# A change to a kernel

A Trainium2 kernel in Tile. Each change is traced through the code before it is run; then its result is given, and at the end why.

## The inputs

From the reference program:

~~~python
D_MODEL = 2048
BATCH = 1
SEQ = 256
DEPTH = 2
DEC_BATCH = 8
DEC_SEQ = 8
PAST_LEN = 1024
PAGE_SIZE = 128
EPS = 1e-6
NEG = -1e30
N_EVEN = (DEPTH + 1) // 2
N_ODD = DEPTH // 2
D_CONV = D_MODEL // 2
CONV_W = 31
HEAD_DIM = 128
DIL_GROUPS = ((128, 1), (512, 4), (2048, 16))
N_DGROUPS = len(DIL_GROUPS)
HEADS_PER_GROUP = 4
D_ATT = N_DGROUPS * HEADS_PER_GROUP * HEAD_DIM
D_ATT_OUT = HEADS_PER_GROUP * HEAD_DIM
CHUNK = 128
D_GATE = D_MODEL
N_SG = 8
D_SG = D_GATE // N_SG
N_MEM = 256
MEM_HEADS = 4
MEM_HEAD_DIM = 128
D_MEMATT = MEM_HEADS * MEM_HEAD_DIM
D_FF = 4 * D_MODEL
kernel_name = 'hybrid_conv_dilated_gmlp_decoder_step'
~~~

The reference program's inputs, by name, type and shape:

~~~text
x_prompt: float32 [1, 256, 2048]
x_sample: float32 [8, 8, 2048]
mem_prompt: float32 [1, 256, 2048]
state_conv: float32 [1, 8, 30, 1024]
cache_k_w128: float32 [1, 8, 128, 4, 128]
cache_v_w128: float32 [1, 8, 128, 4, 128]
cache_k_w512: float32 [1, 8, 512, 4, 128]
cache_v_w512: float32 [1, 8, 512, 4, 128]
cache_k_w2048: float32 [1, 8, 1024, 4, 128]
cache_v_w2048: float32 [1, 8, 1024, 4, 128]
cache_mem_k: float32 [2, 8, 256, 4, 128]
cache_mem_v: float32 [2, 8, 256, 4, 128]
g_mix: float32 [2, 2048]
w_in_e: float32 [1, 2048, 6656]
conv_w: float32 [1, 31, 1024]
conv_b: float32 [1, 1024]
conv_ln_g: float32 [1, 1024]
conv_ln_b: float32 [1, 1024]
q_norm_e: float32 [1, 3, 128]
k_norm_e: float32 [1, 3, 128]
w_out_e: float32 [1, 1536, 2048]
w_in_o: float32 [1, 2048, 4096]
b_in_o: float32 [1, 4096]
v_ln_g: float32 [1, 2048]
v_ln_b: float32 [1, 2048]
w_s: float32 [1, 8, 128, 128]
b_s: float32 [1, 8, 128]
w_out_o: float32 [1, 2048, 2048]
g_xmem: float32 [2, 2048]
g_mem: float32 [2, 2048]
wq_mem: float32 [2, 2048, 512]
wk_mem: float32 [2, 2048, 512]
wv_mem: float32 [2, 2048, 512]
q_norm_mem: float32 [2, 128]
k_norm_mem: float32 [2, 128]
wo_mem: float32 [2, 512, 2048]
g_ffn: float32 [2, 2048]
w_ffn1: float32 [2, 2048, 8192]
w_ffn2: float32 [2, 8192, 2048]
~~~

## The kernel

This version passes the check below. Parts that the changes do not touch are left out, as marked.

~~~python
import concourse.bass as bass
from concourse import bass_isa, mybir
F32 = mybir.dt.float32
F32R = mybir.dt.float32r
BF16 = mybir.dt.bfloat16
AF = mybir.ActivationFunctionType
ALU = mybir.AluOpType
AX = mybir.AxisListType
PSUM = bass.MemoryType.PSUM
P = 128
T = 320
TP = 256
D = 2048
EPS = 1e-6
NEG = -1e30
QS = 128 ** -0.5
A_ORDER = ("C0 Q0 Q1 C1 Q2 C2 Q3 Q4 C3 Q5 C4 Q6 Q7 C5 Q8 C6 R0 C7 R1 R2 R3 R4 R5 R6 R7 R8").split()
def a_cols(name):
    n = int(name[1:])
    if name[0] == "C":
        return [n * P, 1024 + n * P]
    kind, g = divmod(n, 3)
    h0 = 0 if name[0] == "Q" else 2
    return [2048 + kind * 1536 + (g * 4 + h0 + e) * P for e in range(2)]
def stream_order():
    out = []
    def memkv(l, part):
        for k in range(0, 16, 2):
            out.append((part, l, [k, k + 1], None))
    def gemm(name, l, ks, cols):
        for i in range(0, len(ks), 4):
            out.append((name, l, ks[i:i + 4], cols))
    def pairs(name, l, ks, n, off=0):
        for p in range(n):
            gemm(name, l, ks, [off + 2 * p * P, off + (2 * p + 1) * P])
# ... lines 36 to 59 left out
CC = {}
def _cc():
    n = 0
    for nm, w in (("g_mix0", 16), ("g_mix1", 16), ("g_xmem0", 16), ("g_xmem1", 16), ("g_mem0", 16), ("g_mem1", 16),
                  ("g_ffn0", 16), ("g_ffn1", 16), ("conv_w", 8 * 31), ("conv_b", 8), ("ln_g", 8), ("ln_b", 8),
                  ("qn", 3), ("kn", 3), ("b_in", 32), ("vln_g", 16), ("vln_b", 16), ("qnm", 2), ("knm", 2),
                  ("ident", 128)):
        CC[nm] = (n, n + w)
        n += w
    return n
NG = 128
NCC = _cc()
SC = 128 + 512 + 512
SW = SC + 96
MW = SW + 384 + 768
def program(nc, tc, i, o):
    import itertools
    from contextlib import ExitStack
    uid = itertools.count()
    order = stream_order()
    NH = len(order)
    mm = nc.tensor.matmul
    act = nc.scalar.activation
    V = nc.vector
    es = ExitStack()
    base = es.enter_context(tc.tile_pool(name="base", bufs=1))
    wpool = es.enter_context(tc.tile_pool(name="wpool", bufs=3))
    pg = es.enter_context(tc.tile_pool(name="pg", bufs=2, space=PSUM))
    es.enter_context(tc.manual_schedule())
    def mk(pool, shape, tag, dt=F32, bufs=None):
        kw = {} if bufs is None else {"bufs": bufs}
        return pool.tile(list(shape), dt, tag=tag, name=f"{tag}_{next(uid)}", **kw)
    def bc(ap, n):
        return ap.unsqueeze(1).to_broadcast([ap.shape[0], n, ap.shape[-1]])
    RAW, LOOK = 4, 3
    st = {"dma": 0, "split": 0, "use": 0, "look": LOOK}
    raws, split = {}, {}
    def dma_to(n):
        while st["dma"] <= min(n, NH - 1):
            t = mk(wpool, [P, 1024], "raw", bufs=RAW)
            nc.sync.dma_start(out=t, in_=i["wall"][st["dma"]])
            raws[st["dma"]] = t
            st["dma"] += 1
    def split_to(n):
        while st["split"] <= min(n, NH - 1):
            h = st["split"]
            dma_to(h + RAW - 1)
            src = raws.pop(h)
            hi = mk(wpool, [P, 1024], "whi", F32R, LOOK + 1)
            lo = mk(wpool, [P, 1024], "wlo", F32R, LOOK + 1)
            nc.scalar.copy(out=hi, in_=src)
            V.tensor_sub(out=lo, in0=src, in1=hi.bitcast(F32))
            split[h] = (hi, lo)
            st["split"] += 1
    def take():
        n = st["use"]
        split_to(n + st["look"])
        split.pop(n - 1, None)
        st["use"] += 1
        return split[n]
    lanes = {}
    often = {"att", "prm", "pr", "sa", "x", "new"}
    def lane(name, gen):
        lanes.setdefault(name, []).append(gen)
    def step(name):
        q = lanes.get(name)
        while q:
            try:
                next(q[0])
                return True
            except StopIteration:
                q.pop(0)
        return False
    def mini():
        for name in list(lanes):
            if name in often:
                step(name)
    def pump():
        for name in ("evac", "conv", "evac", "conv"):
            step(name)
        for name in list(lanes):
            if name not in ("evac", "conv"):
                step(name)
    def pause(n):
        for _ in range(n):
            yield
    def drain(*names):
        n = 0
        while any(lanes.get(k) for k in names or list(lanes)):
            pump()
            n += 1
            assert n < 5000, {k: len(v) for k, v in lanes.items()}
    posts = []
    def flush():
        while posts:
            posts.pop(0)()
    def products(ps, acts, ks, nk):
# ... lines 157 to 159 left out
        for e, k in enumerate(ks):
# ... lines 161 to 167 left out
            if e == 1:
                mini()
    def gemm(acts, evac, nk=None, after=None):
        nk = nk or 2 * len(acts[0])
        ps = mk(pg, [P, 2, 512], "g")
        for k in range(0, nk, 4):
            products(ps, acts, range(k, k + 4), nk)
            if k + 4 == nk:
                evac(ps)
            if after:
                after(k // 4)
            pump()
    gain, cst = mk(base, [P, NG], "gain"), mk(base, [P, NCC - NG], "cst")
    ones = mk(base, [P, P], "ones")
    small = mk(base, [P, 3], "eps")
    epst = small[:, :1]
    nc.gpsimd.memset(ones, 1.0)
    nc.gpsimd.memset(epst, EPS)
    def cc(name, j=0):
        c = CC[name][0] + j
        return gain[:, c:c + 1] if c < NG else cst[:, c - NG:c - NG + 1]
    ident = cst[:, CC["ident"][0] - NG:]
    def across(dst, src):
        nc.gpsimd.partition_all_reduce(dst, src, P, bass_isa.ReduceOp.add)
    def newton(ps, n, s, a, beside=None, root=True):
        if root:
            act(out=s, in_=ps, func=AF.Abs_reciprocal_sqrt, bias=epst, scale=1.0 / n)
        act(out=a, in_=s, func=AF.Square)
        if beside:
            beside()
        V.scalar_tensor_tensor(out=a, in0=ps, scalar=n * EPS, in1=a, op0=ALU.add, op1=ALU.mult)
        V.tensor_scalar(out=a, in0=a, scalar1=-0.5 / n, scalar2=1.5, op0=ALU.mult, op1=ALU.add)
    def slot(pool, name, n):
        return ([mk(pool, [P, 2, T], f"{name}h{p}", F32R, 1) for p in range(n)],
                [mk(pool, [P, 2, T], f"{name}l{p}", F32R, 1) for p in range(n)])
    def split2(src, hi, lo):
        nc.scalar.copy(out=hi, in_=src)
        V.tensor_sub(out=lo, in0=src, in1=hi.bitcast(F32))
    def gsplit(src, g, hi, lo):
        act(out=hi, in_=src, func=AF.Copy, scale=g)
        V.scalar_tensor_tensor(out=lo, in0=src, scalar=g, in1=hi.bitcast(F32), op0=ALU.mult, op1=ALU.subtract)
    rcol = small[:, 1:3]
    mrow = []
    def memstat(new):
        piece = {}
        def load(q):
            if q < 8:
                piece[q] = new("mraw", [P, 2, TP], F32)
                nc.sync.dma_start(out=piece[q], in_=i["mem"][q])
        load(0)
        load(1)
        acc = new("macc", [P, 2, TP], F32)
        yield
        for q in range(8):
            yield
            sq = piece[q] if q else acc
            act(out=sq, in_=piece[q], func=AF.Square)
            if q:
                V.tensor_add(out=acc, in0=acc, in1=sq)
            load(q + 2)
        V.tensor_add(out=acc[:, 0, :], in0=acc[:, 0, :], in1=acc[:, 1, :])
        yield
        ps = mk(pa, [P, 512], "a")
        mm(out=ps[:, :TP], lhsT=ones, rhs=acc[:, 0, :], start=True, stop=True)
        s, r = new("mrs", [P, TP], F32), new("mr", [P, TP], F32)
        newton(ps[:, :TP], D, s, r)
        V.tensor_mul(out=r, in0=r, in1=s)
        mrow.append(r)
        t = acc.rearrange("p a (b c) -> p (a b) c", c=P)[:, :2, :]
        V.tensor_mul(out=t, in0=r.rearrange("p (b c) -> p b c", c=P), in1=bc(ident, 2))
        V.tensor_reduce(out=rcol, in_=t, axis=AX.X, op=ALU.add)
    def memkv(l, part, new, follow=None, deep=3):
        piece, hl = {}, {}
        def load(q):
            if q < 8:
                piece[q] = new("mraw", [P, 2, TP], F32)
                nc.sync.dma_start(out=piece[q], in_=i["mem"][q])
            elif follow and q == 8:
                follow[0]()
        def prep(k):
            q, e = divmod(k, 2)
            hl[k] = new("mhl", [P, 2, TP], F32R)
            gsplit(piece[q][:, e, :], cc(f"g_mem{l}", k), hl[k][:, 0, :], hl[k][:, 1, :])
            if e == 1:
                load(q + deep)
        def start():
            for q in range(deep):
                load(q)
        def ahead(n=4):
            while len(hl) < min(n, 16):
                prep(len(hl))
            if follow and n > 16:
                follow[1](n - 16)
        def body():
            g = mk(pg, [P, 2, 512], "g")
            for k in range(16):
                ahead(k + 5)
                if k % 2 == 0:
                    wh, wl = take()
                    flush()
                mh, ml = hl[k][:, 0, :], hl[k][:, 1, :]
                o0 = (k % 2) * 512
                if part == "K":
                    for h in range(4):
                        out = g[:, h // 2, (h % 2) * TP:(h % 2) * TP + TP]
                        w1, w2 = wh[:, o0 + h * P:o0 + h * P + P], wl[:, o0 + h * P:o0 + h * P + P]
                        mm(out=out, lhsT=w1, rhs=mh, start=(k == 0 and h % 2 == 0), stop=False, skip_group_check=True)
                        mm(out=out, lhsT=w1, rhs=ml, start=False, stop=False, skip_group_check=True)
                        mm(out=out, lhsT=w2, rhs=mh, start=False, stop=(k == 15 and h % 2 == 1), skip_group_check=True)
                else:
                    w1, w2 = wh[:, o0:o0 + 512], wl[:, o0:o0 + 512]
                    for c in range(2):
                        out = g[:, c, :]
                        m1, m2 = mh[:, c * P:c * P + P], ml[:, c * P:c * P + P]
                        mm(out=out, lhsT=m1, rhs=w1, start=(k == 0), stop=False)
                        mm(out=out, lhsT=m1, rhs=w2, start=False, stop=False)
                        mm(out=out, lhsT=m2, rhs=w1, start=False, stop=(k == 15))
                if k % 2:
                    pump()
                else:
                    mini()
            zs = []
            def scaled():
                for p in range(2):
                    z = new(f"mz{p}", [P, 2, TP], F32)
                    V.tensor_mul(out=z, in0=g[:, p, :].rearrange("p (a b) -> p a b", a=2), in1=bc(mrow[0], 2))
                    zs.append(z)
            if part == "K":
                scaled()
            if part == "V":
                for c in range(2):
                    vt = new(f"mv{c}", [P, 512], F32)
                    act(out=vt, in_=g[:, c, :], func=AF.Copy, scale=rcol[:, c:c + 1])
                    nc.gpsimd.dma_start(out=o["memv"][l, :, c, :], in_=vt)
            def finish():
                for p, z in enumerate(zs):
                    zf = z.rearrange("p a b -> p (a b)")
                    sq = new("mf0", [P, 512], F32)
                    act(out=sq, in_=zf, func=AF.Square)
                    yield
                    ps = mk(pa, [P, 512], "a")
                    mm(out=ps, lhsT=ones, rhs=sq, start=True, stop=True)
                    s, a = new("mf1", [P, 512], F32), new("mf2", [P, 512], F32)
                    newton(ps, P, s, a, lambda: V.scalar_tensor_tensor(
                        out=zf, in0=zf, scalar=cc("knm", l), in1=s, op0=ALU.mult, op1=ALU.mult))
                    out = new(f"mk{p}", [P, 512], F32) if l == 0 else zf
                    V.tensor_mul(out=out, in0=zf, in1=a)
                    nc.gpsimd.dma_start(out=o["memk"][l, p], in_=out)
            if part == "K":
                lane("fin", finish())
        return start, ahead, body
    X = slot(base, "X", 8)
    mb = mk(base, [P, MW], "mask", BF16)
    with tc.tile_pool(name="even", bufs=1) as ep, tc.tile_pool(name="pe", bufs=4, space=PSUM) as pa:
        KVR = 4
        act(out=mk(ep, [P, 1], "smx"), in_=epst, func=AF.Copy)
        nc.sync.dma_start(out=gain, in_=i["gain"])
        xt = [mk(ep, [P, 2, T], "kv", bufs=KVR) for _ in range(4)] + [mk(ep, [P, 2, T], f"y{c}") for c in (2, 3)] + \
             [mk(ep, [P, 2, T], "cbuf", bufs=2) for _ in range(2)]
        for p in range(8):
            nc.sync.dma_start(out=xt[p], in_=i["x"][:, 2 * p:2 * p + 2, :])
            if p % 2:
                dma_to(p // 2)
        nc.sync.dma_start(out=cst, in_=i["cst"])
        mst = []
        rr = []
        def prep_x(n):
            for p in (2 * n, 2 * n + 1):
                for e in range(2):
                    act(out=X[0][p][:, e, :], in_=xt[p][:, e, :], func=AF.Copy, scale=cc("g_mix0", 2 * p + e))
                for e in range(2):
                    V.scalar_tensor_tensor(out=X[1][p][:, e, :], in0=xt[p][:, e, :], scalar=cc("g_mix0", 2 * p + e),
                                           in1=X[0][p][:, e, :].bitcast(F32), op0=ALU.mult, op1=ALU.subtract)
        def sums():
            acc = mk(ep, [P, 2, T], "esq")
            for p in range(8):
                if p == 0:
                    act(out=acc, in_=xt[p], func=AF.Square)
                else:
                    sq = mk(ep, [P, 2, T], ("es", "ea")[p % 2])
                    act(out=sq, in_=xt[p], func=AF.Square)
                    V.tensor_add(out=acc, in0=acc, in1=sq)
                if p % 2:
                    yield
            load_conv(0)
            load_conv(1)
            kv_to(3)
            yield
            ps = mk(pa, [P, 512], "a")
            for e in range(2):
                mm(out=ps[:, :T], lhsT=ones, rhs=acc[:, e, :], start=(e == 0), stop=(e == 1))
            s, r = mk(ep, [P, T], "ea"), mk(ep, [P, T], "rr")
            newton(ps[:, :T], D, s, r)
            V.tensor_mul(out=r, in0=r, in1=s)
            rr.append(r)
            for e, (nm, f) in enumerate((("qn", -QS), ("kn", -1.0))):
                V.tensor_scalar_mul(gneg[:, 3 * e:3 * e + 3], cst[:, CC[nm][0] - NG:CC[nm][1] - NG], f)
        def masks():
            while not rr:
                yield
            mst.extend([mk(ep, [P, SW], "S"), mk(ep, [P, MW - SW], "Sp")])
            nc.sync.dma_start(out=mst[0], in_=i["mask"][:, :SW])
            nc.sync.dma_start(out=mst[1], in_=i["mask"][:, SW:])
            yield from pause(6)
            nc.scalar.copy(out=mb[:, :SW], in_=mst[0])
            yield
            nc.scalar.copy(out=mb[:, SW:], in_=mst[1])
        lane("masks", masks())
        ready = set()
        qk = {}
        vtok = {}
        vnew = {}
        ytile, mixo = {}, {}
        qpad = [mk(ep, [P, 4, 160], f"qpad{g}") for g in range(2)]
        ppad = [mk(ep, [P, 4, 160], f"ppad{c}") for c in range(2)]
        for t in qpad + ppad:
            nc.gpsimd.memset(t, 0.0)
        def diag(t):
            return t.rearrange("p s (j c) -> p s j c", c=40)[:, :, :, 0:8]
        cbuf = {}
        stage, moved = mk(ep, [P, 288], "stage"), []
        nc.gpsimd.memset(stage, 0.0)
        def load_conv(c):
            if c < 8:
                cbuf[c] = mk(ep, [P, 40, 38], "cbuf", bufs=2)
                nc.sync.dma_start(out=cbuf[c][:, 32:, :], in_=i["conv"][c].rearrange("p (b c) -> p b c", c=38))
        def evac_conv(c):
            def f(ps):
                while c not in cbuf or len(moved) < c:
                    step("conv")
                buf = cbuf[c]
                z = mk(ep, [P, 2, T], "ev")
                V.tensor_mul(out=z, in0=ps[:, :, :T], in1=bc(rr[0], 2))
                act(out=z[:, 1, :], in_=z[:, 1, :], func=AF.Sigmoid)
                V.tensor_mul(out=stage[:, 30:286], in0=z[:, 0, :TP], in1=z[:, 1, :TP])
                V.tensor_mul(out=buf[:, 32:, 30:], in0=z[:, 0, TP:].rearrange("p (b c) -> p b c", c=8),
                             in1=z[:, 1, TP:].rearrange("p (b c) -> p b c", c=8))
                nc.gpsimd.dma_start(out=o["conv_s"][c], in_=buf[:, 32:, :].rearrange("p b c -> p (b c)"))
                nc.gpsimd.dma_start(out=o["conv_p"][c], in_=stage[:, 256:286])
                lane("conv", conv(c, buf))
            return f
        ysum = mk(ep, [P, 2, T], "ysum")
        def conv(c, buf):
# ... lines 411 to 415 left out
            for q in range(5):
                n = min(8, 38 - 8 * q)
                nc.scalar.copy(out=buf[:, :32, 8 * q:8 * q + n], in_=stage[:, 8 * q:8 * q + TP].rearrange("p (b c) -> p b c", c=8)[:, :, :n])
            moved.append(c)
            y1 = mk(ep, [P, T], "odd").rearrange("p (b c) -> p b c", c=8)
# ... lines 421 to 431 left out
            if c == 1:
                nc.gpsimd.tensor_copy(out=ysum, in_=ytile[0])
            elif c % 2:
                V.tensor_add(out=ysum, in0=ysum, in1=ytile[c // 2])
            if c == 7:
                yield from conv_ln()
        def conv_ln():
            yield from pause(4)
            ps = mk(pa, [P, 512], "a")
            for e in range(2):
                mm(out=ps[:, :T], lhsT=ones, rhs=ysum[:, e, :], start=(e == 0), stop=(e == 1))
            mean = mk(ep, [P, T], "odd")
            nc.scalar.mul(out=mean, in_=ps[:, :T], mul=1.0 / 1024)
            sq = {}
            for p in range(5):
                if p < 4:
                    V.tensor_sub(out=ytile[p], in0=ytile[p], in1=bc(mean, 2))
                    sq[p] = mk(ep, [P, 2, T], "cbuf", bufs=2) if p else ysum
                    act(out=sq[p], in_=ytile[p], func=AF.Square)
                if p > 1:
                    V.tensor_add(out=ysum, in0=ysum, in1=sq[p - 1])
                yield
            yield from pause(4)
            ps = mk(pa, [P, 512], "a")
            for e in range(2):
                mm(out=ps[:, :T], lhsT=ones, rhs=ysum[:, e, :], start=(e == 0), stop=(e == 1))
            s, r = mk(ep, [P, T], "cbuf", bufs=2), mk(ep, [P, T], "odd")
            newton(ps[:, :T], 1024, s, r)
            V.tensor_mul(out=r, in0=r, in1=s)
            yield
# ... lines 462 to 467 left out
        def evac_head(pr, kind, g):
            def f(ps):
                z = mk(ep, [P, 2, T], f"qk{kind}{g}" if kind < 2 else "ev")
                V.tensor_mul(out=z, in0=ps[:, :, :T], in1=bc(rr[0], 2))
                if kind < 2:
                    sq = mk(ep, [P, 2, T], "esq")
                    n = mk(ep, [P, 2, T], "es")
                    act(out=sq, in_=z, func=AF.Square)
                    across(n, sq)
                    lane("evac", norm(z, n, pr, kind, g))
                else:
                    vs = z
                    nc.gpsimd.dma_start(out=o["kv"][pr, kind - 1, g], in_=vs)
                    lane("evac", values(vs, pr, g))
            return f
        def norm(dst, n, pr, kind, g):
            yield from pause(4)
            s, a = mk(ep, [P, 2, T], "esq"), mk(ep, [P, 2, T], "ea")
            act(out=s, in_=n, func=AF.Abs_reciprocal_sqrt, bias=epst, scale=1.0 / P)
            yield
            act(out=a, in_=s, func=AF.Square, scale=(0.5 / P) ** 0.5)
            V.scalar_tensor_tensor(out=a, in0=n, scalar=P * EPS, in1=a, op0=ALU.add, op1=ALU.mult)
            V.scalar_tensor_tensor(out=a, in0=a, scalar=1.5, in1=s, op0=ALU.subtract, op1=ALU.mult)
            V.scalar_tensor_tensor(out=dst, in0=dst, scalar=gneg[:, 3 * kind + g:3 * kind + g + 1], in1=a, op0=ALU.mult, op1=ALU.mult)
            if kind == 1:
                nc.gpsimd.dma_start(out=o["kv"][pr, 0, g], in_=dst)
            qk[pr, kind, g] = dst
            ready.add((pr, kind, g))
            yield
        vcat = {}
        def values(vs, pr, g):
            yield
            yield
            if g == 0:
                vcat[pr] = mk(ep, [P, 4, 96], "vcat")
            nc.gpsimd.tensor_copy(out=vcat[pr].rearrange("p (h b) c -> p h b c", h=2)[:, :, :, 32 * g:32 * g + 32],
                                  in_=vs[:, :, TP:].rearrange("p h (b c) -> p h b c", c=32))
            n = mk(pa, [P, 512], "a")
            for e in range(4):
                nc.tensor.transpose(n[:, e * P:e * P + P], vs[:, e // 2, (e % 2) * P:(e % 2) * P + P], ident)
            vt = mk(ep, [P, 4, P], f"vtok{g}")
            nc.scalar.copy(out=vt.rearrange("p a b -> p (a b)"), in_=n)
            vtok[pr, g] = vt
            if g == 2:
                yield
                yield
                n = mk(pa, [P, 512], "a")
                for s in range(4):
                    nc.tensor.transpose(n[:96, s * P:s * P + P], vcat[pr][:, s, :], ident)
                vn = mk(ep, [P, 4, P], "vnew")
                nc.scalar.copy(out=vn[:96].rearrange("p a b -> p (a b)"), in_=n[:96])
                vnew[pr] = vn
            ready.add((pr, 2, g))
# ... lines 521 to 523 left out
        def kv_to(n):
            while kvn[0] <= min(n, 71):
                t = mk(ep, [P, 1024], "kv", bufs=KVR)
                nc.sync.dma_start(out=t, in_=i["kv"][kvn[0]])
                kvt[kvn[0]] = t
                kvn[0] += 1
        AHEAD = 5
        def wait(*keys):
            while not all(k in ready for k in keys):
                yield
        def mix(pr, h, t, src):
            if pr == 0:
                if 0 not in mixo:
                    mixo[0] = mk(ep, [P, 2, T], "mixo")
                nc.scalar.copy(out=mixo[0][:, h, t], in_=src)
            else:
                split2(src, M[0][5][:, h, t], M[1][5][:, h, t])
        def attention(pr):
            S = mk(ep, [P, SW], "S")
            yield from wait((pr, 0, 0))
            def place(g):
                for h in range(2):
                    src = qk[pr, 0, g][:, h, TP:].rearrange("p (s j c) -> p s j c", j=4, c=8)
                    nc.gpsimd.tensor_copy(out=diag(qpad[g % 2])[:, 2 * h:2 * h + 2], in_=src)
# ... lines 548 to 579 left out
            mx, sm, pw = mk(ep, [P, 2], "smx"), mk(ep, [P, 2], "ssm"), S[:, :P]
            V.tensor_reduce(out=mx[:, 0:1], in_=S[:, :SC], axis=AX.X, op=ALU.max, negate=True)
            act(out=S[:, :SC], in_=S[:, :SC], func=AF.Exp, bias=mx[:, 0:1], accum_out=sm[:, 0:1])
            yield from pause(5)
            po = mk(pa, [P, 512], "a")
            def weights(c):
                ps = mk(pa, [P, 512], "a")
                n = min(2, 9 - c)
                for e in range(n):
                    nc.tensor.transpose(ps[:, e * P:e * P + P], S[:, (c + e) * P:(c + e) * P + P], ident)
                for e in range(n):
                    nc.scalar.copy(out=diag(ppad[(c + e) % 2]), in_=ps[:, e * P:e * P + P].rearrange("p (s j c) -> p s j c", j=4, c=8))
            weights(0)
            lane("new", attention_new(pr, S, mx, sm))
            yield from pause(3)
            for c in range(9):
# ... lines 596 to 609 left out
            yield
            yield from wait((pr, "new"), *[(pr, 2, g) for g in range(3)])
            act(out=oc, in_=po[:, :P], func=AF.Copy, scale=mx[:, 0:1])
            yield
            ps = mk(pa, [P, 512], "a")
            for s in range(4):
                mm(out=ps[32 * s:32 * s + 32, :P], lhsT=pw[:96, 32 * s:32 * s + 32], rhs=vnew[pr][:96, s, :], start=True, stop=True)
            V.scalar_tensor_tensor(out=oc, in0=ps[:, :P], scalar=mx[:, 1:2], in1=oc, op0=ALU.mult, op1=ALU.add)
            yield
            yield
            ps = mk(pa, [P, 512], "a")
            nc.tensor.transpose(ps[:, :P], oc, ident)
            mix(pr, slice(0, 2), slice(TP, T), ps[:, :P].rearrange("p (h t) -> p h t", h=2))
        def attention_new(pr, S, mx, sm):
            yield from wait(*[(pr, 1, g) for g in range(3)])
            yield from pause(4)
            ps = mk(pa, [P, 512], "a")
            for g in range(3):
                for s in range(4):
                    h, c = s // 2, TP + 32 * (s % 2)
                    mm(out=ps[32 * s:32 * s + 32, 32 * g:32 * g + 32], lhsT=qk[pr, 0, g][:, h, c:c + 32],
                       rhs=qk[pr, 1, g][:, h, c:c + 32], start=True, stop=True)
            new, nm, rs = S[:, SC:], mk(ep, [P, 1], "snm"), mk(ep, [P, 1], "srs")
            V.tensor_add(out=new, in0=ps[:, :96], in1=mb[:, SC:SW])
            V.tensor_reduce(out=mx[:, 1:2], in_=new, axis=AX.X, op=ALU.max, negate=True)
            act(out=new, in_=new, func=AF.Exp, bias=mx[:, 1:2], accum_out=sm[:, 1:2])
            V.tensor_reduce(out=nm, in_=mx, axis=AX.X, op=ALU.min)
            act(out=mx, in_=mx, func=AF.Exp, bias=nm, scale=-1.0)
# ... lines 638 to 641 left out
            yield from pause(4)
            ps = mk(pa, [P, 512], "a")
            nc.tensor.transpose(ps[:96, :P], new, ident)
            nc.scalar.copy(out=S[:96, :P], in_=ps[:96, :P])
            ready.add((pr, "new"))
            yield
        def prompt(pr):
            yield from wait(*[(pr, e, g) for e in range(2) for g in range(3)])
            pts = []
            yield from pause((16, 4)[pr])
            for h in range(2):
                qk_ = [(qk[pr, 0, g][:, h, :], qk[pr, 1, g][:, h, :]) for g in range(3)]
                Sp = mk(ep, [P, 1152], "Sp")
                ps, n = mk(pa, [P, 512], "a"), [mk(pa, [P, 512], "a") for _ in range(2)]
                for g, (q, k) in enumerate(qk_):
                    mm(out=ps[:, g * P:g * P + P], lhsT=q[:, :P], rhs=k[:, :P], start=True, stop=True)
                for g, (q, k) in enumerate(qk_):
                    mm(out=n[g // 2][:, g % 2 * TP:g % 2 * TP + TP], lhsT=q[:, P:TP], rhs=k[:, :TP], start=True, stop=True)
                pm, pd = mk(ep, [P, 2], "pmx"), mk(ep, [P, 2], "psm")
                V.tensor_add(out=Sp[:, :384], in0=ps[:, :384], in1=mb[:, SW:SW + 384])
                V.tensor_add(out=Sp[:, 384:896], in0=n[0], in1=mb[:, SW + 384:SW + 896])
                V.tensor_add(out=Sp[:, 896:], in0=n[1][:, :TP], in1=mb[:, SW + 896:])
                for e, (lo, hi) in enumerate(((0, 384), (384, 1152))):
                    V.tensor_reduce(out=pm[:, e:e + 1], in_=Sp[:, lo:hi], axis=AX.X, op=ALU.max, negate=True)
                yield
                for e, (lo, hi) in enumerate(((0, 384), (384, 1152))):
                    act(out=Sp[:, lo:hi], in_=Sp[:, lo:hi], func=AF.Exp, bias=pm[:, e:e + 1], accum_out=pd[:, e:e + 1])
                yield
                V.reciprocal(out=pd, in_=pd)
                V.tensor_scalar_mul(Sp[:, :384], Sp[:, :384], pd[:, 0:1])
                V.tensor_scalar_mul(Sp[:, 384:], Sp[:, 384:], pd[:, 1:2])
                yield from pause(6)
                pt = mk(ep, [P, 3, 384], "pt", bufs=2)
                turned = [mk(pa, [P, 512], "a") for _ in range(3)]
                for g, dst in enumerate(turned):
                    nc.tensor.transpose(dst[:, :P], Sp[:, g * P:g * P + P], ident)
                    for c in range(2):
                        nc.tensor.transpose(dst[:, P + c * P:2 * P + c * P], Sp[:, 384 + g * TP + c * P:384 + g * TP + c * P + P], ident)
                for g, dst in enumerate(turned):
                    nc.scalar.copy(out=pt[:, g, :], in_=dst[:, :384])
                pts.append(pt)
                yield
                yield
                yield
            yield from wait(*[(pr, 2, g) for g in range(3)])
            yield
            for h in range(2):
                ps = mk(pa, [P, 512], "a")
                for g in range(3):
                    mm(out=ps[:, :TP], lhsT=vtok[pr, g][:, 2 * h, :], rhs=pts[h][:, g, :TP], start=(g == 0), stop=False)
                    mm(out=ps[:, P:TP], lhsT=vtok[pr, g][:, 2 * h + 1, :], rhs=pts[h][:, g, TP:], start=False, stop=(g == 2))
                mix(pr, h, slice(0, TP), ps[:, :TP])
                yield
        lane("att", attention(0))
        lane("att", attention(1))
        lane("prm", prompt(0))
        lane("prm", prompt(1))
        M = ([], [])
        def parts(src):
            p = len(M[0])
            for e in range(2):
                M[e].append(mk(base, [P, 2, T], f"X{'hl'[e]}{p}", F32R, 1))
            if src is not None:
                split2(src, M[0][p], M[1][p])
        def tail(q):
            if q == 1:
                drain("conv")
            if q:
                parts(ytile[2 * q - 2])
                parts(ytile[2 * q - 1])
            if q == 2:
                assert len(lanes["att"]) < 2 and len(lanes["prm"]) < 2
                parts(mixo[0])
                parts(None)
        def late(f):
            def wait_r(ps):
                while not rr:
                    yield
                f(ps)
            return lambda ps: f(ps) if rr else lane("evac", wait_r(ps))
        def begin(q):
            st["look"] = min(q + 2, LOOK)
            if q < 2:
                prep_x(q + 2)
            if q == 2:
                lane("x", sums())
        st["look"] = 1
        prep_x(0)
        split_to(0)
        prep_x(1)
        for at, nm in enumerate(A_ORDER):
            n = int(nm[1:])
            f = evac_conv(n) if nm[0] == "C" else evac_head("QR".index(nm[0]), n // 3, n % 3)
            gemm(X, late(f), after=begin if at == 0 else (lambda q: tail(q) if q < 3 else None) if nm == "R8" else None)
        first = [mk(pg, [P, 2, 512], "g") for _ in range(2)]
        for ps in first:
# ... lines 738 to 741 left out
    pn = es.enter_context(tc.tile_pool(name="pn", bufs=1, space=PSUM))
    pa = es.enter_context(tc.tile_pool(name="pa", bufs=2, space=PSUM))
    xp = es.enter_context(tc.tile_pool(name="xp", bufs=1))
# ... lines 745 to 748 left out
    def residual(gain, dst):
        sqs, late = {}, [lambda: None]
        def parts(p):
            for e in range(2):
                act(out=dst[0][p][:, e, :], in_=x[p][:, e, :], func=AF.Copy, scale=cc(gain, 2 * p + e))
            if p == 0:
                sqs[0] = accx[0] = mk(xp, [P, 2, T], "xacc")
            else:
                sqs[p] = mk(xp, [P, 2, T], "xsq", bufs=2)
            act(out=sqs[p], in_=x[p], func=AF.Square)
        def rest(p):
            for e in range(2):
                V.scalar_tensor_tensor(out=dst[1][p][:, e, :], in0=x[p][:, e, :], scalar=cc(gain, 2 * p + e),
                                       in1=dst[0][p][:, e, :].bitcast(F32), op0=ALU.mult, op1=ALU.subtract)
            if p:
                V.tensor_add(out=accx[0], in0=accx[0], in1=sqs[p])
        def make(p):
            def f(ps):
                V.tensor_add(out=x[p], in0=x[p], in1=ps[:, :, :T])
                if gain is None:
                    nc.sync.dma_start(out=o["y"][:, 2 * p:2 * p + 2, :], in_=x[p])
                    return
                late[0]()
                late[0] = lambda: rest(p)
                posts.append(lambda: parts(p))
                if p == 7:
                    flush()
                    late[0]()
            return f
        return make
    class Later:
        def __init__(self):
            self.r = None
        def __call__(self):
            half, tot = accx[0][:, 0, :], accx[0][:, 1, :]
            V.tensor_add(out=half, in0=half, in1=tot)
            across(tot, half)
            yield
            yield
            s, r = mk(xp, [P, T], "rs"), mk(xp, [P, T], "rr", bufs=2)
            newton(tot, D, s, r)
            V.tensor_mul(out=r, in0=r, in1=s)
            self.r = r
    def rlane():
        w = Later()
        lane("rms", w())
        return w
    def memattn(l, before):
        with tc.tile_pool(name=f"mem{l}", bufs=1) as mp:
            KV = 3
            kvt = {}
            turn = {"K0": itertools.cycle(("Xh6", "Xl6", "Xl7", "Xh0", "Xl0", "Xh1", "Xl1")),
                    "K1": itertools.cycle([f"X{c}{n}" for n in (2, 3, 4, 5) for c in "hl"]),
                    "V": itertools.cycle([f"Y{c}{n}" for n in range(4) for c in "hl"]),
                    "mf": itertools.cycle(("Xl6", "Xl7")), "mraw": itertools.cycle(("xacc", "xsq", "xsq"))}
            def room(which):
                def new(name, shape, dt):
                    if name in ("mf0", "mf1", "mf2"):
                        return mk(base, shape, next(turn["mf"]), dt, 1)
                    if name == "mhl":
                        return mk(xp if which == "V" else base, shape, next(turn[which]), dt, 1)
                    if name in ("mv0", "mv1"):
                        return mvt[:, int(name[2]), :]
                    if name in ("mk0", "mk1"):
                        return mkt[:, 2 * int(name[2]):2 * int(name[2]) + 2, :].rearrange("p a b -> p (a b)")
                    if name == "macc":
                        return mk(base, shape, "Xh7", dt, 1)
                    if name == "mraw" and which != "K0":
                        t = next(turn[name])
                        return mk(xp, shape, t, dt, {"xacc": 1, "xsq": 2}[t])
                    if name in ("mrs", "mr"):
                        return mk(*((xp, [P, T], "rs") if name == "mrs" else (mp, shape, "mr")), dt)[:, :TP]
                    return mk(xp, shape, "z", dt, 2)
                return new
            vstart, vahead, vbody = memkv(l, "V", room("V"))
            mkt, mvt, have = mk(mp, [P, 4, TP], "mk"), mk(mp, [P, 2, 512], "mv"), []
            def load(n):
                kvt[n] = mk(mp, [P, 2048], "kv", bufs=KV)
                nc.sync.dma_start(out=kvt[n], in_=i["memc"][l, n // 4, n % 4])
            def early():
                for n in range(KV):
                    for _ in range(4):
                        yield
                    load(n)
                for p in range(2 * l):
                    yield from pause(2)
                    nc.sync.dma_start(out=mkt[:, 2 * p:2 * p + 2, :], in_=o["memk"][l, p].rearrange("d (h n) -> d h n", h=2))
            lane("early", early())
            if l == 0:
                start1, ahead1, body1 = memkv(1, "K", room("K1"))
                start0, ahead0, body0 = memkv(0, "K", room("K0"), follow=(start1, ahead1), deep=2)
                lane("stat", memstat(room("K0")))
                src = before(lambda p: {6: start0, 7: lambda: ahead0(3)}.get(p, lambda: None)())
                assert mrow
                r = rlane()
                body0()
                body1()
                drain("early")
            else:
                src = before()
                drain("early")
                r = rlane()
            def kv_used(n):
                for k in range(len(kvt), min(8, n + KV)):
                    load(k)
            qg = mk(mp, [P, 1], "qg")
            V.tensor_scalar_mul(qg, cc("qnm", l), QS)
            qpad, ppad = mk(base, [P, 4, 160], "Xl2", F32, 1), [mk(base, [P, 4, 160], f"Xl{3 + c}", F32, 1) for c in range(2)]
            for t in [qpad] + ppad:
                nc.gpsimd.memset(t, 0.0)
            def diag(t):
                return t.rearrange("p s (j c) -> p s j c", c=40)[:, :, :, 0:8]
            O = slot(base, "X", 2)
            q, ready, scored, weighed = {}, set(), set(), set()
            def evac(p):
                def f(ps):
                    z = mk(base, [P, 2, T], f"Xh{2 + p}", F32, 1)
                    V.tensor_mul(out=z, in0=ps[:, :, :T], in1=bc(r.r, 2))
                    sq = mk(base, [P, 2, T], "Xh4", F32, 1)
                    act(out=sq, in_=z, func=AF.Square)
                    lane("evac", norm(z, sq, p))
                return f
            def norm(z, sq, p):
                yield
                yield
                n = mk(pn, [P, 2, 512], "n")
                for e in range(2):
                    mm(out=n[:, e, :T], lhsT=ones, rhs=sq[:, e, :], start=True, stop=True)
                a = mk(base, [P, 2, T], "Xh5", F32, 1)
                newton(n[:, :, :T], P, sq, a, lambda: V.scalar_tensor_tensor(
                    out=z, in0=z, scalar=qg, in1=sq, op0=ALU.mult, op1=ALU.mult))
                V.tensor_mul(out=z, in0=z, in1=a)
                q[p] = z
                while p and 0 not in scored:
                    yield
                for h in range(2):
                    nc.gpsimd.tensor_copy(out=diag(qpad)[:, 2 * h:2 * h + 2],
                                          in_=z[:, h, TP:].rearrange("p (s j c) -> p s j c", j=4, c=8))
                ready.add(p)
                yield
            def prompt():
                pts = []
                def weights(h):
                    qh = q[h // 2][:, h % 2, :]
                    ps = mk(pa, [P, 512], "a")
                    for c in range(2):
                        mm(out=ps[:, c * TP:c * TP + TP], lhsT=qh[:, c * P:c * P + P], rhs=mkt[:, h, :], start=True, stop=True)
                    S = mk(base, [P, 2, TP], "Xh6" if h % 2 else "Xl5", F32, 1)
                    mx, sm = mk(mp, [P, 2], "pmx"), mk(mp, [P, 2], "psm")
                    V.tensor_reduce(out=mx, in_=ps.rearrange("p (c n) -> p c n", c=2), axis=AX.X, op=ALU.max, negate=True)
                    for c in range(2):
                        act(out=S[:, c, :], in_=ps[:, c * TP:c * TP + TP], func=AF.Exp, bias=mx[:, c:c + 1], accum_out=sm[:, c:c + 1])
                    V.reciprocal(out=sm, in_=sm)
                    for c in range(2):
                        V.tensor_scalar_mul(S[:, c, :], S[:, c, :], sm[:, c:c + 1])
                    return S
                def turned(h, S):
                    ps = mk(pa, [P, 512], "a")
                    for kc in range(2):
                        for c in range(2):
                            nc.tensor.transpose(ps[:, (2 * kc + c) * P:(2 * kc + c + 1) * P], S[:, c, kc * P:kc * P + P], ident)
                    pts.append(mk(base, [P, 512], ("Xh7", "Xl6", "Xh4", "Xh5")[h], F32, 1))
                    nc.scalar.copy(out=pts[h], in_=ps)
                for p in range(2):
                    while p not in ready:
                        yield
                    yield from pause((4, 2)[p])
                    S = [weights(2 * p)]
                    yield from pause(2)
                    S.append(weights(2 * p + 1))
                    yield from pause(1)
                    for e in range(2):
                        yield from pause(2)
                        turned(2 * p + e, S[e])
                yield from pause(1)
                while not have:
                    yield
                yield
                for p in range(2):
                    both = mk(pn, [P, 2, 512], "n") if p == 0 else [mk(pa, [P, 512], "a") for _ in range(2)]
                    outs = [both[e] if p else both[:, e, :] for e in range(2)]
                    for h, ps in enumerate(outs, 2 * p):
                        for kc in range(2):
                            mm(out=ps[:, :TP], lhsT=mvt[:, kc, h * P:h * P + P], rhs=pts[h][:, kc * TP:kc * TP + TP],
                               start=(kc == 0), stop=(kc == 1))
                    for e, ps in enumerate(outs):
                        split2(ps[:, :TP], O[0][p][:, e, :TP], O[1][p][:, e, :TP])
            def sample():
                for p in range(2):
                    while p not in ready:
                        yield
                    yield from pause((5, 2)[p])
                    ps = mk(pn, [P, 2, 512], "n")[:, 0, :]
                    for j in range(4):
                        kt = kvt[4 * p + j // 2]
                        for s in range(4):
                            c = (4 * (j % 2) + s) * TP
                            mm(out=ps[32 * s:32 * s + 32, :TP], lhsT=qpad[:, s, 32 * j:32 * j + 32], rhs=kt[:, c:c + TP],
                               start=(j == 0), stop=(j == 3))
                    kv_used(4 * p + 2)
                    scored.add(p)
                    S = mk(mp, [P, TP], "Ss")
                    mx, sm = mk(mp, [P, 1], "smx"), mk(mp, [P, 1], "ssm")
                    V.tensor_reduce(out=mx, in_=ps[:, :TP], axis=AX.X, op=ALU.max, negate=True)
                    act(out=S, in_=ps[:, :TP], func=AF.Exp, bias=mx, accum_out=sm)
                    V.reciprocal(out=sm, in_=sm)
                    yield from pause(3)
                    ps = mk(pa, [P, 512], "a")
                    for c in range(2):
                        nc.tensor.transpose(ps[:, c * P:c * P + P], S[:, c * P:c * P + P], ident)
                    for c in range(2):
                        nc.scalar.copy(out=diag(ppad[c]), in_=ps[:, c * P:c * P + P].rearrange("p (s j c) -> p s j c", j=4, c=8))
                    yield from pause(3)
                    while p and not have:
                        yield
                    ps = mk(pa, [P, 512], "a")
                    for c in range(2):
                        vt = kvt[4 * p + 2 + c]
# ... lines 967 to 974 left out
                    yield from pause(3)
                    ps = mk(pa, [P, 512], "a")
                    nc.tensor.transpose(ps[:, :P], ob, ident)
                    split2(ps[:, :P].rearrange("p (h t) -> p h t", h=2), O[0][p][:, :, TP:], O[1][p][:, :, TP:])
            lane("sa", sample())
            lane("pr", prompt())
            gemm(src, evac(0), after=lambda q: vstart() if q == 3 else None)
            gemm(src, evac(1), after=lambda q: vahead(6) if q == 2 else None)
            vbody()
            have.append(1)
# ... lines 985 to 1011 left out
    def ffn(l, src, gain):
        r = rlane()
        dst = None
        for c in range(4):
            H = slot(base, "X", 8)
            def evac(p):
                def f(ps):
                    z = mk(xp, [P, 2, T], "z", bufs=2)
                    V.tensor_mul(out=z, in0=ps[:, :, :T], in1=bc(r.r, 2))
                    V.scalar_tensor_tensor(out=z, in0=z, scalar=0.0, in1=z, op0=ALU.max, op1=ALU.mult)
                    split2(z, H[0][p], H[1][p])
                return f
            for p in range(8):
                gemm(src, evac(p))
            last = c == 3
            if last and gain:
# ... lines 1028 to 1033 left out
                    def add(ps, p=p):
                        V.tensor_add(out=x[p], in0=x[p], in1=ps[:, :, :T])
                    gemm(H, add)
        return dst
    def odd(src):
        with tc.tile_pool(name="odd", bufs=1) as op:
# ... lines 1040 to 1043 left out
            nc.sync.dma_start(out=tri, in_=i["tri"])
            vt = [mk(base, [P, 2, T], f"Xl{p}", F32, 1) for p in range(8)]
            u = {}
            vs = {}
            def gelu(ps, dst, off):
                z = mk(xp, [P, 2, T], "z", bufs=2)
                V.tensor_mul(out=z, in0=ps[:, :, :T], in1=bc(r.r, 2))
                for e in range(2):
                    act(out=dst[:, e, :], in_=z[:, e, :], func=AF.Gelu, bias=cc("b_in", off + e))
            def evac_v(p):
                def f(ps):
                    gelu(ps, vt[p], 16 + 2 * p)
                    if p == 0:
                        vs[0] = mk(xp, [P, 2, T], "xacc")
                        nc.gpsimd.tensor_copy(out=vs[0], in_=vt[0])
                    else:
                        V.tensor_add(out=vs[0], in0=vs[0], in1=vt[p])
                return f
            def evac_u(p):
                def f(ps):
                    u[p] = mk(op, [P, 2, T], "u", bufs=8)
                    gelu(ps, u[p], 2 * p)
                return f
            G = ([], [])
            def mixer():
# ... lines 1069 to 1073 left out
                V.tensor_add(out=half, in0=half, in1=tot)
                across(tot, half)
                yield
                mean = mk(op, [P, T], "mean")
                nc.scalar.mul(out=mean, in_=tot, mul=1.0 / D)
                sq = {}
                for p in range(9):
                    if p < 8:
                        V.tensor_sub(out=vt[p], in0=vt[p], in1=bc(mean, 2))
                        sq[p] = mk(xp, [P, 2, T], "xsq", bufs=2) if p else vsum
                        act(out=sq[p], in_=vt[p], func=AF.Square)
                    if p > 1:
                        V.tensor_add(out=vsum, in0=vsum, in1=sq[p - 1])
                    yield
                V.tensor_add(out=half, in0=half, in1=tot)
                across(tot, half)
                yield
                yield
                s, rs = mk(xp, [P, T], "rs"), mk(op, [P, T], "vr")
                newton(tot, D, s, rs)
                V.tensor_mul(out=rs, in0=rs, in1=s)
                tks, bsts = {}, {}
                def affine(p):
                    bsts[p] = mk(op, [P, T], "bst", bufs=3)
                    nc.sync.dma_start(out=bsts[p], in_=i["bs"][p])
                    V.tensor_mul(out=vt[p], in0=vt[p], in1=bc(rs, 2))
                    for e in range(2):
                        V.tensor_scalar(out=vt[p][:, e, :], in0=vt[p][:, e, :], scalar1=cc("vln_g", 2 * p + e),
                                        scalar2=cc("vln_b", 2 * p + e), op0=ALU.mult, op1=ALU.add)
                    nc.gpsimd.dma_start(out=o["chunkv"][p], in_=vt[p][:, :, TP:])
                def turned(p):
                    ps, p2 = mk(pa, [P, 512], "a"), mk(pa, [P, 512], "a")
                    for c in range(2):
                        for e in range(2):
                            nc.tensor.transpose(ps[:, (2 * c + e) * P:(2 * c + e + 1) * P], vt[p][:, e, c * P:c * P + P], ident)
                    for e in range(2):
                        nc.tensor.transpose(p2[:, e * P:e * P + P], vt[p][:, e, T - P:], ident)
                    tk = tks[p] = mk(op, [P, 768], "tk")
                    nc.scalar.copy(out=tk[:, :512], in_=ps)
                    nc.scalar.copy(out=tk[:, 512:], in_=p2[:, :TP])
                def gate(p):
                    tk = tks[p]
# ... lines 1116 to 1148 left out
    def even_out(beside):
        dst = slot(*srcslot, 8)
        res = residual("g_xmem0", dst)
        for p in range(2):
            products(first[p], M, range(8, 12), 12)
            res(p)(first[p])
            pump()
        for p in range(2, 8):
            gemm(M, res(p), nk=12)
            beside(p)
        return dst
    def odd_out():
        for p in range(1, 8):
            gemm(G, res(p))
        return dst
    Y = memattn(0, even_out)
    Y = ffn(0, Y, "g_mix1")
    G, dst, res = odd(Y)
    Y = memattn(1, odd_out)
# ... lines 1168 to 1171 left out
OUTS = {
# ... lines 1173 to 1175 left out
def layout(d):
# ... lines 1177 to 1200 left out
    def put(name, v):
        lo, hi = CC[name]
        c[:, lo:hi] = v
# ... lines 1204 to 1270 left out
    a["wsb"][64:] = np.tile(ws[:, :8, :8].transpose(2, 0, 1), (8, 1, 8))
# ... lines 1272 to 1276 left out
    row = np.concatenate([bs, bs, np.tile(bs[:, :8], (1, 8))], 1)
# ... lines 1278 to 1296 left out
def kernel(**inputs):
    import concourse.bacc as _bacc
    import concourse.tile as _tile
    from concourse.bass_utils import run_bass_kernel_spmd as _run
    arrays = layout(inputs)
    nc = _bacc.Bacc("TRN2", target_bir_lowering=False, num_devices=1)
    ins = {k: nc.dram_tensor(f"in_{k}", v.shape, F32, kind="ExternalInput").ap() for k, v in arrays.items()}
    outs = {k: nc.dram_tensor(f"out_{k}", s, F32, kind="ExternalOutput").ap() for k, s in OUTS.items()}
    with _tile.TileContext(nc) as tc:
        program(nc, tc, ins, outs)
    r = _run(nc, [{f"in_{k}": v for k, v in arrays.items()}], core_ids=[0])
    return collect({k: r.results[0][f"out_{k}"] for k in OUTS})
~~~

## The check

Each version is built for the chip and then run in the instruction-level simulator with its race detector on. The run must end, and the outputs must be finite and agree with the reference within bounds. A version can fail by a data race, a semaphore race, a deadlock, NaN or inf, wrong values, a read of memory that it has not written, or a refusal by the build. The simulator fills memory that was never written with NaN and refuses most reads of bytes that still belong to an earlier tile. Tile gives a tile its slot at its first write; tiles of one tag take their slots in the order in which the code first writes them, while other ready work may be reordered; a deadlock over slots is found when the kernel is built.

## Change 1, to the kernel above

~~~diff
--- before.py
+++ after.py
@@ -302,12 +302,12 @@
             def finish():
                 for p, z in enumerate(zs):
                     zf = z.rearrange("p a b -> p (a b)")
-                    sq = new("mf0", [P, 512], F32)
+                    sq, ps = new("mf0", [P, 512], F32), new("mf1", [P, 512], F32)
                     act(out=sq, in_=zf, func=AF.Square)
+                    across(ps, sq)
                     yield
-                    ps = mk(pa, [P, 512], "a")
-                    mm(out=ps, lhsT=ones, rhs=sq, start=True, stop=True)
-                    s, a = new("mf1", [P, 512], F32), new("mf2", [P, 512], F32)
+                    yield
+                    s, a = sq, new("mf2", [P, 512], F32)
                     newton(ps, P, s, a, lambda: V.scalar_tensor_tensor(
                         out=zf, in0=zf, scalar=cc("knm", l), in1=s, op0=ALU.mult, op1=ALU.mult))
                     out = new(f"mk{p}", [P, 512], F32) if l == 0 else zf
@@ -800,7 +800,7 @@
             turn = {"K0": itertools.cycle(("Xh6", "Xl6", "Xl7", "Xh0", "Xl0", "Xh1", "Xl1")),
                     "K1": itertools.cycle([f"X{c}{n}" for n in (2, 3, 4, 5) for c in "hl"]),
                     "V": itertools.cycle([f"Y{c}{n}" for n in range(4) for c in "hl"]),
-                    "mf": itertools.cycle(("Xl6", "Xl7")), "mraw": itertools.cycle(("xacc", "xsq", "xsq"))}
+                    "mf": itertools.cycle(("Xl6", "Xl7", "Xh7")), "mraw": itertools.cycle(("xacc", "xsq", "xsq"))}
             def room(which):
                 def new(name, shape, dt):
                     if name in ("mf0", "mf1", "mf2"):
@@ -864,26 +864,24 @@
                 def f(ps):
                     z = mk(base, [P, 2, T], f"Xh{2 + p}", F32, 1)
                     V.tensor_mul(out=z, in0=ps[:, :, :T], in1=bc(r.r, 2))
-                    sq = mk(base, [P, 2, T], "Xh4", F32, 1)
+                    sq, n = mk(base, [P, 2, T], "Xh4", F32, 1), mk(base, [P, 2, T], ("Xh6", "Xl7")[p], F32, 1)
                     act(out=sq, in_=z, func=AF.Square)
-                    lane("evac", norm(z, sq, p))
+                    across(n, sq)
+                    lane("evac", norm(z, sq, n, p))
                 return f
-            def norm(z, sq, p):
-                yield
-                yield
-                n = mk(pn, [P, 2, 512], "n")
-                for e in range(2):
-                    mm(out=n[:, e, :T], lhsT=ones, rhs=sq[:, e, :], start=True, stop=True)
+            def norm(z, sq, n, p):
+                yield
+                yield
                 a = mk(base, [P, 2, T], "Xh5", F32, 1)
-                newton(n[:, :, :T], P, sq, a, lambda: V.scalar_tensor_tensor(
+                newton(n, P, sq, a, lambda: V.scalar_tensor_tensor(
                     out=z, in0=z, scalar=qg, in1=sq, op0=ALU.mult, op1=ALU.mult))
                 V.tensor_mul(out=z, in0=z, in1=a)
                 q[p] = z
                 while p and 0 not in scored:
                     yield
                 for h in range(2):
-                    nc.gpsimd.tensor_copy(out=diag(qpad)[:, 2 * h:2 * h + 2],
-                                          in_=z[:, h, TP:].rearrange("p (s j c) -> p s j c", j=4, c=8))
+                    nc.scalar.copy(out=diag(qpad)[:, 2 * h:2 * h + 2],
+                                   in_=z[:, h, TP:].rearrange("p (s j c) -> p s j c", j=4, c=8))
                 ready.add(p)
                 yield
             def prompt():
~~~

### Trace

1. The diff, in order.
 - `finish()`: `sq` (mf0) and `ps` (mf1) are now both SBUF tiles. `across(ps, sq)` replaces the ones-matmul into `pa` tag "a". There are two yields instead of one, and `s` is now `sq`.
 - `turn["mf"]`: the cycle gains "Xh7".
 - `evac(p)`: adds `n` on tag `("Xh6", "Xl7")[p]`, and `across(n, sq)`.
 - `norm`: takes `n` as a parameter, loses the `pn` tile and its matmuls, and calls `newton(n, ...)`.
 - The `qpad` copies move from GpSimd to ScalarE.

2. The mf tags. Each pass of `for p, z in enumerate(zs)` draws mf0, mf1, mf2, which is Xl6, Xl7, Xh7. Three draws close the cycle, so p=1 and the second `finish` draw the same three. Within a pass `sq`, `ps` and `a` are all live in newton and have distinct tags. With the old two-entry cycle, mf2 would have landed on the tag of `sq`, now reused as `s`; the third entry prevents that. Each tile is [P,512] F32, 2048 bytes, against 2560 for the [P,2,T] tag, so no slot grows.

3. Does an earlier tile still hold Xh7, Xl6 or Xl7 when body0's `finish` starts?
 - Xh7 last held `macc`. `memstat` reads it last in `V.tensor_reduce(out=rcol, in_=t...)`, in the same step that appends to `mrow`; `assert mrow` comes before `body0()`.
 - K0's mhl tiles cycle over seven tags: k=9 is Xl7, k=14 Xh6, k=15 Xl6. All are consumed by matmuls inside body0, and `lane("fin", finish())` comes after that loop.
 - K1's mhl tiles use X2 to X5 only.
 The earlier tenants' last accesses are therefore written before the new first writes.

4. Fin lane timing. The generator now takes five steps: p=0 act and across; the second yield; p=0 newton plus p=1 act and across; the second yield; p=1 newton and the end. body1 pumps at each odd k, eight times, so body0's `finish` ends at pump 5. That matters because `zs` lie on xp "z" with 2 bufs, and body1's `scaled()` writes two more z tiles only after all eight pumps. Both old tiles have had their last read by then, so no slot cycle arises.

5. body1's `finish` runs during `gemm(src, evac(0))`, or earlier if `drain("early")` pumps. In the latest case its steps fall on pumps 1 to 4 of that gemm and pump 1 of the next. `gemm` calls `evac(ps)` before its fourth pump. `evac(0)` then writes n on Xh6, which fin never uses. `evac(1)` comes before the second gemm's fourth pump, after seven pumps in all; it writes n on Xl7, whose last mf1 read was at pump 5.

6. Xh7 and Xl6 are also `pts[0]` and `pts[1]`. Can `turned` write them before fin ends? `norm` for p=0 gets two evac steps in pump 4 and reaches `ready.add(0)` in pump 5. The lanes dict already holds "fin" before "sa" and "pr", so fin's fifth step precedes pr's step in that pump. pr then pauses 4, 2, 1 and 2 more steps before `turned(0, ...)`. The order holds.

7. Xh6 in `prompt`: `S = mk(base, [P, 2, TP], "Xh6" if h % 2 else "Xl5", ...)`. n for p=0 is read last in `newton`, which `norm` issues before adding 0 to `ready`; S for h=1 is written only after that. For p=1, n is on Xl7, which S, pts, qpad (Xl2), ppad (Xl3, Xl4), z (Xh2, Xh3), sq (Xh4), a (Xh5) and O (X0, X1) all avoid. S for h=1 may thus stay alive across `evac(1)`.

8. For l=1 no `finish` runs. Xl7 held `vt[7]` of `odd`. The gate code is partly left out, but `gemm(G, res(p))` in `odd_out` runs for p to 7 before `src` is returned, so the gating work that reads vt should be written earlier. V's mhl tiles are Y tags in xp. Nothing printed collides with Xh6 or Xl7.

9. Operands of the new `across`. `partition_all_reduce(dst, src, P, add)` gets SBUF fp32 tiles. In `evac(p)` they are [P,2,T], the shape `evac_head` already passes; in `finish` they are [P,512], contiguous like the [P,T] use. GpSimd touches no PSUM here, which the Trainium skill's PSUM page forbids. The sum over 128 partitions, replicated on each, is what the ones-matmul gave, so `1.0 / n` with n = P still fits.

10. `newton` with SBUF `ps`. The first act writes `s` over `sq`, after `across` has read `sq`; the framework tracks that write-after-read and adds the wait. Square into `a`, the `beside` call and the two V ops all use matching shapes: [P,512] in `finish`, [P,2,T] in `norm`. The stt takes `ps` and `a`, both SBUF starting at partition 0, so the VectorE page's hazard of inputs starting in different quadrants does not apply. `zf` is multiplied by `s` in `beside` before `V.tensor_mul(out=out, in0=zf, in1=a)`, as before.

11. Initialisation: `across` writes every element of n and ps before newton reads them. mf2 `a` is written whole by Square. The tags' first writes are whole tiles for the ranges read later.

12. The ScalarE copy into `qpad`: destination `diag(qpad)[:, 2*h:2*h+2]` is [P,2,4,8]. The source is 64 columns split with j=4, c=8, giving s=2, so the shapes agree. The `ppad` copies already write this diag form from ScalarE. `qpad` is zeroed by a GpSimd memset, so the write now crosses engines; Tile sees both accesses to one tile and places the wait. For p=1, `while p and 0 not in scored` still puts the copy after the p=0 score matmuls in the code.

13. Removed PSUM users. `finish` drops one "a" tile per pass and `norm` drops its "n" tile. "n" is still written by `sample` and by `prompt`; with one buffer, a user fewer only lifts waits. No later reader names the removed tiles.

14. GpSimd queue order: the memk stores, the memsets and each `across` depend only on work written before them. The GpSimd page warns that successive Pool instructions are no barrier between cores; here `across` reads what ScalarE wrote, and its result is read by ScalarE and VectorE, both through tracked waits.

15. Weighing: no fault was found in the printed lines. The riskiest new access is mf2 and mf1 on Xh7 and Xl7 against `pts[0]` and n of p=1; it is closed by fin ending at pump 5, ahead of `turned` and `evac(1)`. Residual doubt lies in the left-out lines of `odd` and `sample`. The forecast is that the version passes.

Verdict before the run: it passes the check (chance of passing: 86 in 100).

### Result

The version passed the check. It also gave the right result on a Trainium2 chip.

## Why change 1 passed

A near version deadlocked:

~~~text
DeadlockException: Deadlock detected!
Tile Xl7_952_6689 (needed by I-6691, InstPartitionAllReduce from kernel.py::191) is waiting for a slot of tag 'Xl7' of pool 'base' (bufs=1); all of that tag's slots are held by Xl7_946_6653.
Tile raw_965_6776 (needed by I-6777, InstDMACopy from kernel.py::100) is waiting for a slot of tag 'raw' of pool 'wpool' (bufs=4); all of that tag's slots are held by raw_941_6614, raw_947_6656, raw_957_6699, raw_962_6746.
If the tiles on a line above must be live at the same time, raise bufs= for their tag or give some of them another tag.
  line 1303, in kernel: with _tile.TileContext(nc) as tc:
~~~

From that version to this one:

~~~diff
--- before.py
+++ after.py
@@ -865,5 +865,5 @@
                     z = mk(base, [P, 2, T], f"Xh{2 + p}", F32, 1)
                     V.tensor_mul(out=z, in0=ps[:, :, :T], in1=bc(r.r, 2))
-                    sq, n = mk(base, [P, 2, T], "Xh4", F32, 1), mk(base, [P, 2, T], "Xl7", F32, 1)
+                    sq, n = mk(base, [P, 2, T], "Xh4", F32, 1), mk(base, [P, 2, T], ("Xh6", "Xl7")[p], F32, 1)
                     act(out=sq, in_=z, func=AF.Square)
                     across(n, sq)
~~~

The tightest place is where `evac(0)` meets the last `finish()`. That generator is added after body1's pumps, so its five steps fall on pumps 1 to 4 of `gemm(src, evac(0))` and pump 1 of the next gemm, unless `drain("early")` pumps first.

Pump 3 writes the second `ps` (mf1, tag Xl7), which `newton` reads only at the fifth step. `evac(0)` comes between pumps 3 and 4. Here `("Xh6", "Xl7")[p]` gives `n` Xh6, a tag outside the mf cycle. `evac(1)` takes Xl7 after seven pumps, when `finish()` is over.

The near version put both on "Xl7". Its message fits: from Xl7_946 the printed `mk` calls count raw 947, two split tiles, z, sq, then n at 952, the waiter. So the holder is very likely the second mf1.

In the fifth pump `pump()` steps "evac" before "fin". Norm's `newton(n, ...)` therefore precedes on ScalarE the `newton` that would free Xl7. The weight splits queue behind it, which fits the raw tile waiting for a slot.

The deciding rule comes from the code and the message: with one slot per tag, the old tile's last reader must not be queued behind work that needs the new tile.

The trace in hindsight. The forecast was right. Step 5 decided it: `n` for p=0 sits on Xh6, "which fin never uses", and `evac(1)` comes after seven pumps while mf1's last read is at pump 5. Both counts hold.

Step 15 ranked Xl7 against `n` of p=1 as the riskiest, while the near version broke at p=0; step 5 had already covered that place.

Step 8 rested on left-out lines of `odd`, and step 15 named `odd` and `sample` as open. The passing run settles those doubts for this version. It also settles the operands of steps 9 and 12, in the simulator and, by the right result, on the chip.

To carry over. When a reduction moves from PSUM into a one-slot SBUF tag shared with another generator's scratch, count the pumps to see whether that scratch still has a reader to come. Check also in which order `pump()` steps the two lanes.
